# A change to a kernel

A Trainium2 kernel in Tile. Each change is traced through the code before it is run; then its result is given, and at the end why.

## The inputs

From the reference program:

~~~python
D_MODEL = 1024
BATCH = 1
SEQ = 1024
DEPTH = 1
HEAD_DIM = 64
BLOCK = 128
RMS_EPS = 1e-6
SUBLN_EPS = 1e-5
A_HEADS = 4
A_QK = A_HEADS * 2 * HEAD_DIM
A_WIDTH = A_HEADS * 2 * HEAD_DIM
B_HEADS = 8
B_KV_HEADS = 2
B_GROUP = B_HEADS // B_KV_HEADS
B_WIDTH = B_HEADS * HEAD_DIM
B_KV = B_KV_HEADS * HEAD_DIM
WINDOW = 128
C_HEADS = 8
C_WIDTH = C_HEADS * HEAD_DIM
N_BRANCH = 3
SPLITS = (A_QK, A_QK, A_WIDTH, A_WIDTH,
          B_WIDTH, B_KV, B_KV, B_WIDTH,
          C_WIDTH, C_WIDTH, C_WIDTH, C_HEADS, C_WIDTH,
          N_BRANCH * D_MODEL)
D_IN = sum(SPLITS)
kernel_name = "hybrid_diff_swa_fox_gated_block"
_drawn_inputs = setup_inputs
def setup_inputs(seed: int = 0) -> dict:
    key = jax.random.key(seed)
    ks = jax.random.split(key, 16)
    f32 = jnp.float32
    nrm = lambda k, shape: jax.random.normal(k, shape, dtype=f32)
    return {
        "x": nrm(ks[0], (BATCH, SEQ, D_MODEL)),
        "norm_gain": 1.0 + 0.05 * nrm(ks[1], (DEPTH, D_MODEL)),
        "w_in": nrm(ks[2], (DEPTH, D_MODEL, D_IN)) * D_MODEL ** -0.5,
        "b_forget": 0.1 * nrm(ks[3], (DEPTH, C_HEADS)),
        "lambda_q1": 0.1 * nrm(ks[4], (DEPTH, HEAD_DIM)),
        "lambda_k1": 0.1 * nrm(ks[5], (DEPTH, HEAD_DIM)),
        "lambda_q2": 0.1 * nrm(ks[6], (DEPTH, HEAD_DIM)),
        "lambda_k2": 0.1 * nrm(ks[7], (DEPTH, HEAD_DIM)),
        "subln_gain": 1.0 + 0.05 * nrm(ks[8], (DEPTH, 2 * HEAD_DIM)),
        "sinks": 0.5 * nrm(ks[9], (DEPTH, B_HEADS)),
        "w_up_a": nrm(ks[10], (DEPTH, A_WIDTH, D_MODEL)) * A_WIDTH ** -0.5,
        "w_up_b": nrm(ks[11], (DEPTH, B_WIDTH, D_MODEL)) * B_WIDTH ** -0.5,
        "w_up_c": nrm(ks[12], (DEPTH, C_WIDTH, D_MODEL)) * C_WIDTH ** -0.5,
        "w_o": nrm(ks[13], (DEPTH, D_MODEL, D_MODEL)) * D_MODEL ** -0.5,
        "final_gain": 1.0 + 0.05 * nrm(ks[14], (D_MODEL,)),
    }
def setup_inputs(seed=0):
    import zlib
    import numpy as np
    out = dict(_drawn_inputs(seed))
    spreads = {}
    factors = {'b_forget': 5.764,
     'lambda_k1': 7.219,
     'lambda_q2': 7.594,
     'lambda_k2': 2.919,
     'subln_gain': 4.479,
     'sinks': 8.0}
    for name, (base, spread) in spreads.items():
        noise = np.random.default_rng([zlib.crc32(name.encode()), seed]).standard_normal(out[name].shape)
        drawn = base * np.exp(spread * noise) if base else spread * noise
        out[name] = __import__('jax').numpy.asarray(drawn.astype(out[name].dtype))
    for name, factor in factors.items():
        out[name] = (out[name] * factor).astype(out[name].dtype)
    return out
~~~

## The kernel

This version passes the check below. Parts that the changes do not touch are left out, as marked.

~~~python
import math
from contextlib import ExitStack
import concourse.bass as bass
import concourse.tile as tile
from concourse import mybir
from concourse.masks import make_identity
from concourse._compat import with_exitstack
F32 = mybir.dt.float32
F32R = mybir.dt.float32r
AF = mybir.ActivationFunctionType
ALU = mybir.AluOpType
PSUM = bass.MemoryType.PSUM
DRAM = bass.MemoryType.DRAM
P = 128
S = 1024
D = 1024
NK = D // P
NB = S // P
NEG = -1.0e30
QA, KA, VA, GA = 0, 512, 1024, 1536
QB, KB, VB, GB = 2048, 2560, 2688, 2816
QC, KC, VC, FC, GC = 3328, 3840, 4352, 4864, 4872
GM = 5384
SCALE = 0.125
# ... lines 25 to 37 stand in the diff
    nc = tc.nc
    x = x[0]
    out = out[0]
    norm_gain = norm_gain[0]
    w_in = w_in[0].rearrange("(kt p) e -> p kt e", p=P)
    w_o = w_o[0]
    w_up = {"a": w_up_a[0], "b": w_up_b[0], "c": w_up_c[0]}
    const = ctx.enter_context(tc.tile_pool(name="const", bufs=1))
    hp_ = ctx.enter_context(tc.tile_pool(name="hp", bufs=1))
    wp = ctx.enter_context(tc.tile_pool(name="wp", bufs=NW))
    small = ctx.enter_context(tc.tile_pool(name="small", bufs=4))
# ... lines 49 to 59 stand in the diff
    def rsqrt_small(dst, src, n, scale, eps, tag, pool=None):
        pool, nb = (pool, 1) if pool else (small, 4)
        v = pool.tile([P, n], F32, name=tag + "_v", bufs=nb)
# ... lines 63 to 72 left out
    def split(src, hi, lo, act=False):
        if act:
            nc.scalar.copy(hi, src)
        else:
            nc.gpsimd.tensor_scalar(out=hi, in0=src, scalar1=1.0, scalar2=1.0, op0=ALU.mult, op1=ALU.mult)
        nc.gpsimd.tensor_tensor(lo, src, hi.bitcast(F32), ALU.subtract)
    def mm3(ps, w, r, start=True, stop=True, n=4):
        for k in range(n):
            nc.tensor.matmul(ps, w[0][:, k, :], r[0][:, k, :], start=start and k == 0, stop=False)
            nc.tensor.matmul(ps, w[0][:, k, :], r[1][:, k, :], start=False, stop=False)
            nc.tensor.matmul(ps, w[1][:, k, :], r[0][:, k, :], start=False, stop=stop and k == n - 1)
# ... lines 84 to 92 stand in the diff
    nlam = const.tile([P, 1], F32, name="nlam")
    qscale_b = const.tile([P, 4], F32, name="qscale_b")
    for h in range(8):
        nc.vector.memset(qscale_b[64 * (h % 2):64 * (h % 2) + 64, h // 2:h // 2 + 1], SCALE / SLOPES_B[h])
    lf = const.tile([P, NB, 8], F32, name="lf")
    ugains = const.tile([P, 1], F32, name="ugains")
# ... lines 99 to 105 stand in the diff
        return load_st(w_in[:, 4 * i:4 * i + 4, col0:col0 + P])
    def operand(st, act=False):
        wh = wp.tile([P, 4, P], F32R, name="w_hi", bufs=NW)
        wl = wp.tile([P, 4, P], F32R, name="w_lo", bufs=NW)
        split(st, wh, wl, act)
        return wh, wl
    def direct_tile(col0, psum, act=False):
        w = [operand(load_half(col0, i), act) for i in range(2)]
        for c in range(2):
            ps = psum()
            mm3(ps, w[0], hb[0, c], stop=False)
            mm3(ps, w[1], hb[1, c], start=False)
            yield c, ps
    def strassen_pair(col1, col2, tb, psum, pool, act=True):
# ... lines 120 to 122 left out
            t = pool.tile([P, 4, P], F32, name="w_sf", tag="w_sf", bufs=NSF)
# ... lines 124 to 156 left out
        nc.vector.tensor_tensor(u2, v2, u2, ALU.add)
        yield 0, 1, u2
        q = psum()
# ... lines 160 to 169 stand in the diff
            tc.tile_pool(name="ps_m", bufs=5, space=PSUM) as ps_m:
        def psum1():
            return ps_m.tile([P, 512], F32, name="pm")
        with tc.tile_pool(name="xp", bufs=2) as xp:
# ... lines 174 to 177 left out
            def prep(sb, xt):
                hr = xp.tile([P, D], F32, name="hr", bufs=3)
                ss = small.tile([P, 1], F32, name="ss")
# ... lines 181 to 185 left out
                for i in range(2):
                    pt = ps_t.tile([P, 4, P], F32, name="pt")
                    for k in range(4):
                        nc.tensor.transpose(pt[:, k, :], hr[:, (4 * i + k) * P:(4 * i + k + 1) * P], ident)
                    hs = hb[i, j][0][:, :, o * P:(o + 1) * P]
                    ls = hb[i, j][1][:, :, o * P:(o + 1) * P]
# ... lines 192 to 215 stand in the diff
                w = []
                for i in range(2):
                    wh = blk.tile([P, 4, n], F32R, name=f"vw_h{ch}{i}", tag="blk", padded_shape=[P, 4, 512])
                    wl = blk.tile([P, 4, n], F32R, name=f"vw_l{ch}{i}", tag="blk", padded_shape=[P, 4, 512])
                    for k in (0, 2):
                        ws = xp.tile([P, 2, n], F32, name=f"vw_s{ch}", tag="vw_s", bufs=2, padded_shape=[P, 2, 392])
# ... lines 222 to 248 left out
            def late_consts():
                nc.sync.dma_start(sink_bc, sinks[0].partition_broadcast(P))
                nc.vector.tensor_scalar_mul(nsink, sink_bc, -1.0)
# ... lines 252 to 257 stand in the diff
            nc.sync.dma_start(gain, norm_gain.partition_broadcast(P))
            w0 = load_vw(0)
# ... lines 260 to 276 stand in the diff
                lo = qkp.tile([P, 512], F32R, name="qk_lo", bufs=3)
                if isinstance(scale, float):
                    nc.scalar.activation(hi, src, AF.Copy, scale=scale)
                else:
                    nc.scalar.activation(hi, src, AF.Identity, scale=scale)
                nc.vector.scalar_tensor_tensor(lo, src, scale, hi.bitcast(F32), ALU.mult, ALU.subtract)
                for t, v in enumerate((hi, lo)):
# ... lines 284 to 329 stand in the diff
            for c in (1, 0):
                ts[c] = at.tile([P, 512], F32R, name="qk", tag="qk", bufs=18)
                for d, t in enumerate(parts):
                    nc.sync.dma_start(ts[c][64 * d:64 * d + 64, :].bitcast(F32), qd[t, r, c * 512:c * 512 + 512])
            return ts
        def load_q(row, m):
            return load_rows(row, m, (0, 1))
        def load_k(row, m):
# ... lines 338 to 343 left out
            ps = ps_s.tile([P, 512], F32, name="sc")
# ... lines 345 to 381 left out
        def transposed(srcs, a=0):
            tp = ps_t2.tile([P, 512], F32, name="tp")
            for o, blk_ in srcs:
                nc.tensor.transpose(tp[:, o:o + P], blk_, ident)
            if a:
                nz[0] += 1
                pt = ptz[nz[0] % 2]
            else:
                pt = at.tile([P, 2, 512], F32R, name="pt", bufs=2)
# ... lines 391 to 397 stand in the diff
                last = t == g
                order = [2 * t + 1, 2 * t] if last else [2 * t, 2 * t + 1]
                def tr(t=t, last=last, order=order):
# ... lines 401 to 406 left out
                def pv(t=t, last=last, order=order):
# ... lines 408 to 410 left out
                    mms = [(lt, st_[t][:, part, 256 * j:256 * j + 256]) for j, kb in enumerate(order)
                           for lt, part in lhs(kb)]
                    for n, (l_, r_) in enumerate(mms):
# ... lines 414 to 419 stand in the diff
        def store_y64(y, n, dst):
            t = at.tile([64, 512], F32, name="y_lo", tag="y_st", bufs=2)
            nc.scalar.copy(t[:, :n], y[64:128, :n])
# ... lines 423 to 448 left out
                ps = ps_s.tile([P, 512], F32, name="sc")
# ... lines 450 to 481 left out
        def part_c(u, hp, hh, g):
# ... lines 483 to 487 left out
            def prep():
                if "ck" not in u:
                    u["ck"] = at.tile([P, S], F32, name="ck", tag="f", bufs=NF)
                    nc.sync.dma_start(u["ck"], cd[h].partition_broadcast(P))
                ck = u["ck"]
                dk = st_["dk"] = at.tile([P, S], F32, name="dk", tag="f", bufs=NF)
                nc.gpsimd.tensor_scalar(out=dk[:, :L], in0=ck[:, :L], scalar1=-1.0, scalar2=ck[:, q0:q0 + 1],
                                        op0=ALU.mult, op1=ALU.add)
                nc.gpsimd.affine_select(out=dk[:, L - P:L], in_=dk[:, L - P:L], pattern=[[-1, P]],
                                        compare_op=ALU.is_ge, fill=NEG, base=0, channel_multiplier=1)
# ... lines 498 to 506 left out
            for i in (2 * g + 1, 2 * g):
                sa += softmax_rows(lambda: u["q"], lambda: u["k"], i, [0] if i < 4 else [0, 512],
                                   lambda k0, n: st_["dk"][:, k0:k0 + n], 1.0, "c", lambda e, r, i=i: done(i, e, r))
            def lhs(kb):
# ... lines 511 to 517 stand in the diff
            es = {}
            def done(m, i, e, r):
# ... lines 520 to 528 left out
            for i in (2 * g, 2 * g + 1):
                L = P * (i + 1)
                for m in range(2):
                    sa += softmax_rows(lambda m=m: u["q"][m], lambda m=m: u["k"][m], i, [0] if i < 4 else [0, 512],
                                       lambda k0, n, L=L: posA[:, S - L + k0:S - L + k0 + n], SLOPES_A[h],
                                       "a%d" % (m + 1), lambda e, r, m=m, i=i: done(m, i, e, r))
            def lhs(kb):
# ... lines 536 to 544 stand in the diff
        def load_b(u, kv):
            if kv == 0:
                vb["v"] = load_v(0)
            r = slice(20 * P + 64 * kv, 20 * P + 64 * kv + 64)
            u["k"] = []
            for t in range(2):
                tg = ("e", NE) if kv and t else ("f", NF)
                k = at.tile([P, S], F32R, name=f"kb{kv}{t}", tag=tg[0], bufs=tg[1])
                for d in range(2):
                    nc.sync.dma_start(k[64 * d:64 * d + 64, :].bitcast(F32), qd[t, r, :])
                u["k"].append(k)
            u["q"] = [load_q(16 + 2 * kv + t, m) for t in range(2) for m in range(2)]
# ... lines 557 to 563 left out
        def load_a(u, h):
            u["v"] = load_v(5 + h)
            u["q"], u["k"] = [None, None], [None, None]
            for m in range(2):
# ... lines 568 to 624 stand in the diff
        for n in range(len(parts) + LAG):
            while ahead < min(n + AHEAD + 1, len(parts)):
# ... lines 627 to 650 left out
            while sa or tv:
# ... lines 652 to 654 left out
                else:
                    c, f = tv.pop(0)
# ... lines 657 to 796 stand in the diff
            j, o = divmod(sb, 4)
            osl = slice(o * P, o * P + P)
# ... lines 799 to 811 stand in the diff
            nc.vector.tensor_tensor(ss, ss2[:, 0:1], ss2[:, 1:2], ALU.add)
            rstd = small.tile([P, 1], F32, name="rstd")
# ... lines 814 to 820 left out
def kernel(**inputs):
# ... lines 822 to 828 left out
    for name in _INS:
        a = _np.ascontiguousarray(inputs[name])
        arrays[f"in_{name}_dram"] = a
        args.append(nc.dram_tensor(f"in_{name}_dram", a.shape, _mybir.dt.from_np(a.dtype), kind="ExternalInput").ap())
    for i, (shape, dtype) in enumerate(_OUTS):
        dt = _mybir.dt.from_np(_np.dtype(dtype))
        args.append(nc.dram_tensor(f"out_{i}_dram", shape, dt, kind="ExternalOutput").ap())
# ... lines 836 to 840 left out
~~~

## The check

Each version is built for the chip and then run in the instruction-level simulator with its race detector on. The run must end, and the outputs must be finite and agree with the reference within bounds. A version can fail by a data race, a semaphore race, a deadlock, NaN or inf, wrong values, a read of memory that it has not written, or a refusal by the build. The simulator fills memory that was never written with NaN and refuses most reads of bytes that still belong to an earlier tile. Tile gives a tile its slot at its first write; tiles of one tag take their slots in the order in which the code first writes them, while other ready work may be reordered; a deadlock over slots is found when the kernel is built. The race detector takes semaphore waits and drains, with what follows from them, as order. Queue order serves between TensorE's matmuls and transposes, except in the row-tile case below; on another engine it does not order a compute instruction's write after an earlier compute instruction's read, whatever the distance. It also counts as data races, when nothing orders them, two engines on one PSUM bank and 32-partition quadrant, reads included; two matmuls from different row tiles of one tiling mode into one bank and quadrant; and two Pool instructions in which different Q7 cores both read or both write the same 16 partitions, the cores being counted from each operand's start partition. A wait on an engine's compute instruction covers its earlier compute instructions. Most reads of SBUF or PSUM bytes last written under another tensor's name are refused, padding included.

## Change 1, to the kernel above

~~~diff
--- before.py
+++ after.py
@@ -25,13 +25,14 @@
 SLOPES_A = [2.0 ** (-2 * (h + 1)) for h in range(4)]
 SLOPES_B = [2.0 ** (-(h + 1)) for h in range(8)]
 LAM_INIT = 0.8 - 0.6 * math.exp(0.0)
-NW, NSF = 4, 4
+NST, NW, NSF = 6, 3, 4
 NE, NF = 6, 3
 BP, BS, BT, BY = 2, 2, 2, 2
 LAG, AHEAD, TVLAG = 2, 3, 1
-BRANCH = (1, 2, 0)
-EARLY = ([(2, d) for d in range(8)] + [(1, d) for d in (6, 7, 4, 5, 2, 3, 0, 1)] + [(0, d) for d in (6, 7, 4, 5)])[:16]
-FILL_0, FILL_B, FILL_C, FILL_A = 24, 0.8, 0.6, 0.75
+ND = 6
+DIRECT = [(1, d) for d in range(NK - ND, NK)]
+FILL_0, FILL_MAX, FILL_A, FILL_C, FILL_B = 24, 4, 0.75, 0.4, 0.4
+GSTEP, GWAIT = 1.0, 5.0
 @with_exitstack
 def hybrid_block_kernel(ctx, tc, x, norm_gain, w_in, b_forget, lambda_q1, lambda_k1, lambda_q2, lambda_k2,
                         subln_gain, sinks, w_up_a, w_up_b, w_up_c, w_o, final_gain, out):
@@ -49,11 +50,11 @@
     dram = ctx.enter_context(tc.tile_pool(name="dram", bufs=1, space=DRAM))
     vd = dram.tile([S, 9, 2 * P], F32, name="vd")
     qd = dram.tile([2, 21 * P, S], F32, name="qd")
-    td = dram.tile([4, 2, P, 4, 512], F32, name="td")
     cd = dram.tile([8, S], F32, name="cd")
     yd = {b: dram.tile([512, S], F32, name=f"yd_{b}") for b in "abc"}
     gmd = dram.tile([3, NK, P, S], F32, name="gmd")
-    md = {b: dram.tile([NK, P, S], F32, name=f"md_{b}") for b in "bc"}
+    sgd = dram.tile([3, 4, P, S], F32, name="sgd")
+    md = {b: dram.tile([NK, P, S], F32, name=f"md_{b}") for b in "ac"}
     rd = dram.tile([32, P], F32, name="rd")
     ident = const.tile([P, P], F32, name="ident")
     make_identity(nc, ident)
@@ -84,9 +85,7 @@
     hb = {}
     for i in range(2):
         for j in range(2):
-            tg = "h12" if (i, j) == (0, 1) else "h"
-            hb[i, j] = [hp_.tile([P, 4, 512], F32R, name=f"h{i}{j}{t}", tag=tg, bufs=2 if tg == "h12" else 6)
-                        for t in "hl"]
+            hb[i, j] = [hp_.tile([P, 4, 512], F32R, name=f"h{i}{j}{t}", tag="h", bufs=8) for t in "hl"]
     sink_bc = const.tile([P, 8], F32, name="sink_bc")
     nsink = const.tile([P, 8], F32, name="nsink")
     bf_bc = const.tile([P, 8], F32, name="bf_bc")
@@ -99,7 +98,7 @@
     ones = const.tile([P, 2], F32, name="ones")
     nc.vector.memset(ones, 1.0)
     def load_st(src):
-        st = wp.tile([P, 4, P], F32, name="w_st", bufs=NW)
+        st = wp.tile([P, 4, P], F32, name="w_st", bufs=NST)
         nc.sync.dma_start(st, src)
         return st
     def load_half(col0, i):
@@ -160,10 +159,6 @@
         mm3(q, operand(a22, act), tb[4])
         nc.vector.tensor_tensor(u3, u3, q, ALU.subtract)
         yield 1, 0, u3
-    def load_t(m, tiles):
-        for t in range(2):
-            nc.sync.dma_start(tiles[t].bitcast(F32), td[m - 1, t])
-        return tiles
     v_cols = ([(VB, 128), (FC, 8), (VC, 256)], [(VC + 256, 256), (VA, 128)], [(VA + 128, 384)])
     with tc.tile_pool(name="blk", bufs=8) as blk, \
             tc.tile_pool(name="ps_t", bufs=3, space=PSUM) as ps_t, \
@@ -192,24 +187,32 @@
                     nc.scalar.copy(hs, pt)
                     nc.vector.tensor_tensor(ls, pt, hs.bitcast(F32), ALU.subtract)
                 return hr
-            def t_blocks(o, ha, hbb):
-                tr = [xp.tile([P, 512], F32, name=f"tr{m}", tag="tr", bufs=3) for m in range(3)]
-                nc.gpsimd.tensor_tensor(tr[0], hbb[:, 0:512], ha[:, 0:512], ALU.subtract)
-                nc.gpsimd.tensor_tensor(tr[1], hbb[:, 512:1024], tr[0], ALU.subtract)
-                nc.gpsimd.tensor_tensor(tr[2], hbb[:, 512:1024], hbb[:, 0:512], ALU.subtract)
-                for m in range(4):
-                    if m == 3:
-                        tr.append(xp.tile([P, 512], F32, name="tr3", tag="tr", bufs=3))
-                        nc.gpsimd.tensor_tensor(tr[3], tr[1], ha[:, 512:1024], ALU.subtract)
-                    pt = ps_t.tile([P, 4, P], F32, name="pt")
-                    for k in range(4):
-                        nc.tensor.transpose(pt[:, k, :], tr[m][:, k * P:(k + 1) * P], ident)
-                    th = xp.tile([P, 4, P], F32R, name="th")
-                    tl = xp.tile([P, 4, P], F32R, name="tl")
-                    nc.scalar.copy(th, pt)
-                    nc.vector.tensor_tensor(tl, pt, th.bitcast(F32), ALU.subtract)
-                    for t, src in enumerate((th, tl)):
-                        nc.sync.dma_start(td[m, t, :, :, o * P:(o + 1) * P], src.bitcast(F32))
+            def t_part(o, ms):
+                sl = slice(o * P, o * P + P)
+                def tmp():
+                    return xp.tile([P, 4, P], F32, name="ts", tag="ts", bufs=7)
+                def whole(pair, eng):
+                    r = tmp()
+                    eng.tensor_tensor(r, pair[0][:, :, sl].bitcast(F32), pair[1][:, :, sl].bitcast(F32), ALU.add)
+                    return r
+                def diff(a, b, eng):
+                    r = tmp()
+                    eng.tensor_tensor(r, a, b, ALU.subtract)
+                    return r
+                def put(m, r, eng):
+                    hi, lo = (t[:, :, sl] for t in tb[m])
+                    nc.scalar.copy(hi, r)
+                    eng.tensor_tensor(lo, r, hi.bitcast(F32), ALU.subtract)
+                v, g = nc.vector, nc.gpsimd
+                r12 = whole(hb[0, 1], v)
+                if 2 in ms:
+                    r22 = whole(hb[1, 1], v)
+                    put(3, diff(r22, r12, v), g)
+                    t1 = diff(r12, whole(hb[0, 0], g), v)
+                    put(2, diff(r22, t1, v), g)
+                else:
+                    put(1, diff(r12, whole(hb[0, 0], g), v), g)
+                    put(4, diff(whole(tb[2], v), whole(hb[1, 0], g), v), v)
             def load_vw(ch):
                 parts = v_cols[ch]
                 n = sum(c for _, c in parts)
@@ -252,6 +255,46 @@
                 nc.sync.dma_start(bf_bc, b_forget[0].partition_broadcast(P))
                 nc.sync.dma_start(ugains, subln_gain[0].unsqueeze(1))
                 nc.vector.tensor_scalar_mul(ugains, ugains, 1.0 - LAM_INIT)
+            def forget():
+                lf2 = lf.rearrange("p a b -> p (a b)")
+                az = xp.tile([P, 64], F32, name="az", bufs=1)
+                nc.vector.scalar_tensor_tensor(az, lf2, -1.0, lf2, ALU.mult, ALU.min)
+                ez = xp.tile([P, 64], F32, name="ez", bufs=1)
+                nc.scalar.activation(ez, az, AF.Exp)
+                u = xp.tile([P, 64], F32, name="u1", bufs=1)
+                nc.vector.tensor_scalar_add(u, ez, 1.0)
+                lu = xp.tile([P, 64], F32, name="lu", bufs=1)
+                nc.scalar.activation(lu, u, AF.Ln)
+                nc.vector.tensor_scalar_add(u, u, -1.0)
+                zr = xp.tile([P, 64], F32, name="zr", bufs=1)
+                nc.vector.tensor_scalar(out=zr, in0=u, scalar1=0.0, scalar2=1.0, op0=ALU.is_equal, op1=ALU.mult)
+                nc.vector.tensor_tensor(u, u, zr, ALU.add)
+                nc.vector.reciprocal(az, u)
+                nc.vector.tensor_tensor(lu, lu, az, ALU.mult)
+                nc.vector.tensor_tensor(lu, lu, zr, ALU.add)
+                nc.vector.tensor_tensor(lu, lu, ez, ALU.mult)
+                nc.vector.scalar_tensor_tensor(lf2, lf2, 0.0, lu, ALU.min, ALU.subtract)
+                lfT, cT = (xp.tile([P, S], F32, name=f"fg{t}", tag="hr", bufs=3)[:8, :] for t in range(2))
+                for half in range(2):
+                    pt = ps_t.tile([P, 4, P], F32, name="ptc", tag="pt")
+                    for j in range(4):
+                        nc.tensor.transpose(pt[:8, j, :], lf[:, half * 4 + j, :], ident)
+                    nc.vector.tensor_copy(lfT[:, half * 512:half * 512 + 512], pt[:8].rearrange("p a b -> p (a b)"))
+                nc.vector.tensor_tensor_scan(out=cT, data0=lfT, data1=lfT, initial=0.0, op0=ALU.add, op1=ALU.min)
+                nc.sync.dma_start(cd, cT)
+            def lambdas():
+                lam_t = xp.tile([P, 2], F32, name="lam_t", bufs=1)
+                for j, (a, b) in enumerate(((lambda_q1, lambda_k1), (lambda_q2, lambda_k2))):
+                    la = xp.tile([P, 64], F32, name=f"la{j}", bufs=1)
+                    lb = xp.tile([P, 64], F32, name=f"lb{j}", bufs=1)
+                    nc.sync.dma_start(la, a[0].partition_broadcast(P))
+                    nc.sync.dma_start(lb, b[0].partition_broadcast(P))
+                    nc.vector.tensor_tensor_reduce(out=la, in0=la, in1=lb, op0=ALU.mult, op1=ALU.add, scale=1.0,
+                                                   scalar=0.0, accum_out=lam_t[:, j:j + 1])
+                lam_e = xp.tile([P, 2], F32, name="lam_e", bufs=1)
+                nc.scalar.activation(lam_e, lam_t, AF.Exp)
+                nc.vector.tensor_tensor(nlam, lam_e[:, 1:2], lam_e[:, 0:1], ALU.subtract)
+                nc.vector.tensor_scalar_add(nlam, nlam, -LAM_INIT)
             order = [0, 4, 1, 5, 2, 6, 3, 7]
             xts = {sb: load_x(sb) for sb in order[:2]}
             gain = xp.tile([P, D], F32, name="gain", bufs=1)
@@ -260,17 +303,31 @@
             for sb in order[2:]:
                 xts[sb] = load_x(sb)
             late_consts()
-            hr = {0: prep(0, xts[0]), 4: prep(4, xts[4])}
+            prep(0, xts[0])
+            prep(4, xts[4])
             for n, sb in enumerate(order):
                 v_block(0, *w0, sb)
                 if n + 2 < NB:
-                    hr[order[n + 2]] = prep(order[n + 2], xts[order[n + 2]])
-                if n % 2 == 0:
-                    t_blocks(sb, hr[sb], hr[sb + 4])
-            for ch in (1, 2):
-                w0 = load_vw(ch)
-                for sb in range(NB):
-                    v_block(ch, *w0, sb)
+                    prep(order[n + 2], xts[order[n + 2]])
+            w0 = load_vw(1)
+            for sb in range(NB):
+                v_block(1, *w0, sb)
+                if sb == 1:
+                    lambdas()
+                if sb == 3:
+                    forget()
+            w0 = load_vw(2)
+            tb = {}
+            for m in (2, 3):
+                tb[m] = [blk.tile([P, 4, 512], F32R, name=f"t{m}{t}", tag="blk") for t in range(2)]
+            for sb in range(NB):
+                v_block(2, *w0, sb)
+                if sb % 2:
+                    t_part(sb // 2, (2, 3))
+            for m in (1, 4):
+                tb[m] = [blk.tile([P, 4, 512], F32R, name=f"t{m}{t}", tag="blk") for t in range(2)]
+            for o in range(4):
+                t_part(o, (1, 4))
         with tc.tile_pool(name="qkp", bufs=2, reuse_waits="tile") as qkp:
             def spill(row, scale, c, src):
                 hi = qkp.tile([P, 512], F32R, name="qk_hi", bufs=3)
@@ -284,46 +341,145 @@
                     nc.sync.dma_start(qd[t, row * P:row * P + P, c * 512:c * 512 + 512], v.bitcast(F32))
             for c, ps in direct_tile(KB, psum1, True):
                 spill(20, 1.0, c, ps)
-            tb = {m: load_t(m, [blk.tile([P, 4, 512], F32R, name=f"t{m}{t}", tag="blk") for t in range(2)])
-                  for m in (2, 3, 1, 4)}
-            tiles = [(QB + t * P, qscale_b[:, t:t + 1], 16 + t) for t in range(4)]
+            def silu(row):
+                def put(c, src):
+                    sg = qkp.tile([P, 512], F32, name="sg", tag="qk_hi", bufs=3)
+                    nc.scalar.activation(sg, src, AF.Sigmoid)
+                    nc.vector.tensor_tensor(sg, src, sg, ALU.mult)
+                    nc.sync.dma_start(sgd[row // 4, row % 4, :, c * 512:c * 512 + 512], sg)
+                return put
+            def sigm(bi, d):
+                def put(c, src):
+                    sg = qkp.tile([P, 512], F32, name="sg", tag="qk_hi", bufs=3)
+                    nc.scalar.activation(sg, src, AF.Sigmoid)
+                    nc.sync.dma_start(gmd[bi, d, :, c * 512:c * 512 + 512], sg)
+                return put
+            def qk(row, scale):
+                return lambda c, src: spill(row, scale, c, src)
+            tiles = []
+            for h in range(4):
+                tiles += [(QA + h * P, qk(8 + h, SCALE / SLOPES_A[h])), (KA + h * P, qk(12 + h, 1.0))]
             for hp in range(4):
-                tiles += [(QC + hp * P, SCALE, hp), (KC + hp * P, 1.0, 4 + hp)]
-            for h in range(4):
-                tiles += [(QA + h * P, SCALE / SLOPES_A[h], 8 + h), (KA + h * P, 1.0, 12 + h)]
-            for n in range(0, 20, 2):
+                tiles += [(QC + hp * P, qk(hp, SCALE)), (KC + hp * P, qk(4 + hp, 1.0))]
+            tiles += [(QB + t * P, qk(16 + t, qscale_b[:, t:t + 1])) for t in range(4)]
+            for bi, col in enumerate((GA, GB, GC)):
+                tiles += [(col + t * P, silu(4 * bi + t)) for t in range(4)]
+            tiles += [(GM + (bi * NK + d) * P, sigm(bi, d)) for bi in (0, 2, 1) for d in range(NK)
+                      if (bi, d) not in DIRECT]
+            for n in range(0, len(tiles), 2):
                 for j, c, src in strassen_pair(tiles[n][0], tiles[n + 1][0], tb, psum1, qkp):
-                    spill(tiles[n + j][2], tiles[n + j][1], c, src)
+                    tiles[n + j][1](c, src)
+    cur = {}
+    yg = {}
+    ready = {"d": True, "a": False, "c": False, "b": False}
+    def direct_item(bi, d):
+        w = []
+        def pre1():
+            sts = [load_half(GM + bi * D + d * P, i) for i in range(2)]
+            w.append(operand(sts[0]))
+            w.append(sts[1])
+        def pre2():
+            w[1] = operand(w[1])
+        def run():
+            for c in range(2):
+                ps = cur["psum"]()
+                for i in range(2):
+                    for k in range(4):
+                        f, l = i == 0 and k == 0, i == 1 and k == 3
+                        r = hb[i, c]
+                        nc.tensor.matmul(ps, w[i][0][:, k, :], r[0][:, k, :], start=f, stop=False)
+                        nc.tensor.matmul(ps, w[i][0][:, k, :], r[1][:, k, :], start=False, stop=False)
+                        nc.tensor.matmul(ps, w[i][1][:, k, :], r[0][:, k, :], start=False, stop=l)
+                        if l:
+                            gr = wp.tile([P, 512], F32, name="gr", tag="w_st", bufs=NST)
+                            nc.scalar.copy(gr, ps)
+                            nc.sync.dma_start(gmd[bi, d, :, c * 512:c * 512 + 512], gr)
+                        yield
+        return "d", pre1, pre2, run
+    def row_tile(src):
+        t = wp.tile([P, 512], F32, name="row", tag="w_st", bufs=NST)
+        nc.sync.dma_start(t, src)
+        return t
+    def up_item(br, d, prev=None):
+        bi = "abc".index(br)
+        w = []
+        def pre1():
+            upw = w_up[br].rearrange("(kt p) d -> p kt d", p=P)
+            w.append(operand(load_st(upw[:, :, d * P:d * P + P]), br != "a"))
+        def run():
+            sig = [row_tile(gmd[bi, d, :, c * 512:c * 512 + 512]) for c in range(2)]
+            if (bi, d) in DIRECT:
+                for t in sig:
+                    nc.scalar.activation(t, t, AF.Sigmoid)
+            for c in range(2):
+                sl = slice(c * 512, c * 512 + 512)
+                if prev:
+                    pm = row_tile(md[prev][d, :, sl])
+                ps = cur["psum"]()
+                y = yg[br][c]
+                for k in range(4):
+                    nc.tensor.matmul(ps, w[0][0][:, k, :], y[0][:, k, :], start=k == 0, stop=False)
+                    nc.tensor.matmul(ps, w[0][0][:, k, :], y[1][:, k, :], start=False, stop=False)
+                    nc.tensor.matmul(ps, w[0][1][:, k, :], y[0][:, k, :], start=False, stop=k == 3)
+                    if k == 3:
+                        nc.vector.tensor_tensor(sig[c], ps, sig[c], ALU.mult)
+                        if prev:
+                            (nc.vector if br == "b" else nc.gpsimd).tensor_tensor(sig[c], sig[c], pm, ALU.add)
+                        if br == "b":
+                            cur["merge"](d, c, sig[c])
+                        else:
+                            nc.sync.dma_start(md[br][d, :, sl], sig[c])
+                    yield
+        return br, pre1, lambda: None, run
+    def fillers():
+        started = 0
+        for n, (need, pre1, pre2, run) in enumerate(queue):
+            while not ready[need]:
+                yield False
+            if started <= n:
+                pre1()
+                pre2()
+                started = n + 1
+            for m, _ in enumerate(run()):
+                if m == 0 and n + 1 < len(queue) and ready[queue[n + 1][0]]:
+                    queue[n + 1][1]()
+                    started = n + 2
+                yield True
+            if started > n + 1:
+                queue[n + 1][2]()
+    queue = [direct_item(bi, d) for bi, d in DIRECT]
+    queue += [up_item("a", d) for d in range(NK)] + [up_item("c", d, "a") for d in range(NK)]
+    queue += [up_item("b", d, "c") for d in range(NK)]
+    filler = fillers()
+    owed = [0.0]
+    def fill(n):
+        owed[0] += n
+        while owed[0] >= 1:
+            owed[0] -= 1
+            if not next(filler, False):
+                owed[0] = min(owed[0], FILL_MAX)
+                break
+    def gate_tiles(br):
+        yg[br] = [[hp_.tile([P, 4, 512], F32R, name=f"yg_{br}{c}{t}", tag="h", bufs=8) for t in range(2)]
+                  for c in range(2)]
+    def gate(br, t, c, act=False):
+        sl = slice(c * 512, c * 512 + 512)
+        yt = row_tile(yd[br][t * P:t * P + P, sl])
+        if br == "a":
+            rb = row_tile(rd[t * NB + 4 * c:t * NB + 4 * c + 4, :].rearrange("a b -> (a b)").partition_broadcast(P))
+            nc.vector.scalar_tensor_tensor(yt, yt, ugains, rb, ALU.mult, ALU.mult)
+        sg = row_tile(sgd["abc".index(br), t, :, sl])
+        nc.vector.tensor_tensor(yt, yt, sg, ALU.mult)
+        split(yt, yg[br][c][0][:, t, :], yg[br][c][1][:, t, :], True)
     with tc.tile_pool(name="at", bufs=2, reuse_waits="tile") as at, \
             tc.tile_pool(name="ps_p", bufs=BP, space=PSUM, reuse_waits="tile") as ps_p, \
             tc.tile_pool(name="ps_s", bufs=BS, space=PSUM, reuse_waits="tile") as ps_s, \
             tc.tile_pool(name="ps_t2", bufs=BT, space=PSUM, reuse_waits="tile") as ps_t2, \
             tc.tile_pool(name="ps_y", bufs=BY, space=PSUM, reuse_waits="tile") as ps_y, \
             tc.manual_schedule(engines={mybir.EngineType.PE}):
-        def fillers():
-            for bi, d in EARLY:
-                w = [operand(load_half(GM + BRANCH[bi] * D + d * P, i)) for i in range(2)]
-                for c in range(2):
-                    ps = ps_p.tile([P, 512], F32, name="pj")
-                    for i in range(2):
-                        for k in range(4):
-                            f, l = i == 0 and k == 0, i == 1 and k == 3
-                            r = hb[i, c]
-                            nc.tensor.matmul(ps, w[i][0][:, k, :], r[0][:, k, :], start=f, stop=False)
-                            nc.tensor.matmul(ps, w[i][0][:, k, :], r[1][:, k, :], start=False, stop=False)
-                            nc.tensor.matmul(ps, w[i][1][:, k, :], r[0][:, k, :], start=False, stop=l)
-                            if l:
-                                gr = at.tile([P, 512], F32, name="gr", tag="y_st", bufs=2)
-                                nc.scalar.copy(gr, ps)
-                                nc.sync.dma_start(gmd[bi, d, :, c * 512:c * 512 + 512], gr)
-                            yield
-        filler = fillers()
-        owed = [0.0]
-        def fill(n):
-            owed[0] += n
-            while owed[0] >= 1:
-                owed[0] -= 1
-                next(filler, None)
+        def psum2():
+            return ps_p.tile([P, 512], F32, name="pj")
+        cur["psum"] = psum2
         def load_rows(row, m, parts):
             r = slice(row * P + 64 * m, row * P + 64 * m + 64)
             ts = [None, None]
@@ -391,7 +547,7 @@
             nc.scalar.copy(pt[:, 0, a:], tp[:, a:])
             nc.vector.tensor_tensor(pt[:, 1, a:], tp[:, a:], pt[:, 0, a:].bitcast(F32), ALU.subtract)
             return pt
-        def pv_pair(g, w, lhs, nmm, done):
+        def pv_pair(g, w, lhs, nmm, done, finish=lambda: None):
             st_ = {}
             ta, va = [], []
             for t in range(g + 1):
@@ -414,6 +570,7 @@
                         nc.tensor.matmul(y[:, :256], l_, r_, start=t == 0 and n == 0, stop=last and n == len(mms) - 1)
                     if last:
                         done(y)
+                        finish()
                 ta.append((0.44, tr))
                 va.append((0.107 * 2 * nmm, pv))
             return ta, va
@@ -511,7 +668,8 @@
                 lt = u["v"][:, kb, P * hh:P * hh + P]
                 return [(lt, 0), (lt, 1)]
             ta, va = pv_pair(g, w, lhs, 2, lambda y: store_y64(y, 256, yd["c"][h * 64:h * 64 + 64,
-                                                                               g * 256:g * 256 + 256]))
+                                                                               g * 256:g * 256 + 256]),
+                             lambda: gates("c", 3.0) if (h, g) == (7, 0) else None)
             return sa, ta, va, prep
         def part_a(u, h, g):
             w = {}
@@ -536,9 +694,22 @@
                 v = u["v"]
                 return [(v[:, kb, 0:P], 0), (v[:, kb, 0:P], 1), (v[:, kb, P:2 * P], 0)]
             def store(y):
-                ya = at.tile([P, 256], F32, name="ya", tag="y_st", bufs=2, padded_shape=[P, 512])
-                nc.scalar.copy(ya, y[:, :256])
-                nc.sync.dma_start(yd["a"][h * P:h * P + P, g * 256:g * 256 + 256], ya)
+                ya = at.tile([P, 512], F32, name="ya", tag="y_st", bufs=2)
+                nc.scalar.copy(ya[:, :256], y[:, :256])
+                nc.sync.dma_start(yd["a"][h * P:h * P + P, g * 256:g * 256 + 256], ya[:, :256])
+                nc.gpsimd.tensor_tensor(ya[:, 256:], ya[:, :256], ya[:, :256], ALU.mult)
+                def sums():
+                    pn = psum2()
+                    for i in range(2):
+                        nc.tensor.matmul(pn[:, 2 * i:2 * i + 2], ya[:, 256 + i * P:256 + i * P + P], ones, start=True,
+                                         stop=True)
+                    o = h * NB + 2 * g
+                    nc.vector.tensor_copy(ssa[:, o:o + 2], pn[:, 0:4].rearrange("p (a b) -> p a b", b=2)[:, :, 0])
+                after(2.0, sums)
+                if h == 3 and g == 0:
+                    after(3.0, head_rstd)
+                    after(6.0, head_store)
+                    gates("a", 12.0)
             ta, va = pv_pair(g, w, lhs, 3, store)
             return sa, ta, va, lambda: None
         vb = {}
@@ -568,57 +739,53 @@
                 u["q"][m] = load_q(8 + h, m)
                 u["k"][m] = load_k(12 + h, m)
         parts = []
-        for kv in range(2):
+        for h in range(4):
             u = {}
-            parts += [((lambda u=u, kv=kv: load_b(u, kv)) if i == 0 else None, "b", part_b(u, kv, i)) for i in range(NB)]
+            parts += [((lambda u=u, h=h: load_a(u, h)) if g == 3 else None, "a", part_a(u, h, g)) for g in (3, 2, 1, 0)]
         for hp in range(4):
             for hh in range(2):
                 u = {}
                 parts += [((lambda u=u, hp=hp, hh=hh: load_c(u, hp, hh)) if g == 3 else None, "c", part_c(u, hp, hh, g))
                           for g in (3, 2, 1, 0)]
-        for h in range(4):
+        for kv in range(2):
             u = {}
-            parts += [((lambda u=u, h=h: load_a(u, h)) if g == 3 else None, "a", part_a(u, h, g)) for g in (3, 2, 1, 0)]
-        def forget():
-            lf2 = lf.rearrange("p a b -> p (a b)")
-            az = at.tile([P, 64], F32, name="az", tag="s64", bufs=7, padded_shape=[P, 64])
-            nc.vector.scalar_tensor_tensor(az, lf2, -1.0, lf2, ALU.mult, ALU.min)
-            ez = at.tile([P, 64], F32, name="ez", tag="s64", bufs=7, padded_shape=[P, 64])
-            nc.scalar.activation(ez, az, AF.Exp)
-            u = at.tile([P, 64], F32, name="u1", tag="s64", bufs=7, padded_shape=[P, 64])
-            nc.vector.tensor_scalar_add(u, ez, 1.0)
-            lu = at.tile([P, 64], F32, name="lu", tag="s64", bufs=7, padded_shape=[P, 64])
-            nc.scalar.activation(lu, u, AF.Ln)
-            nc.vector.tensor_scalar_add(u, u, -1.0)
-            zr = at.tile([P, 64], F32, name="zr", tag="s64", bufs=7, padded_shape=[P, 64])
-            nc.vector.tensor_scalar(out=zr, in0=u, scalar1=0.0, scalar2=1.0, op0=ALU.is_equal, op1=ALU.mult)
-            nc.vector.tensor_tensor(u, u, zr, ALU.add)
-            nc.vector.reciprocal(az, u)
-            nc.vector.tensor_tensor(lu, lu, az, ALU.mult)
-            nc.vector.tensor_tensor(lu, lu, zr, ALU.add)
-            nc.vector.tensor_tensor(lu, lu, ez, ALU.mult)
-            nc.vector.scalar_tensor_tensor(lf2, lf2, 0.0, lu, ALU.min, ALU.subtract)
-            fgt = at.tile([P, 2, S], F32, name="fgt", tag="v")
-            lfT, cT = fgt[:8, 0, :], fgt[:8, 1, :]
-            for half in range(2):
-                pt = ps_t2.tile([P, 4, P], F32, name="ptc", tag="tp")
-                for j in range(4):
-                    nc.tensor.transpose(pt[:8, j, :], lf[:, half * 4 + j, :], ident)
-                nc.vector.tensor_copy(lfT[:, half * 512:half * 512 + 512], pt[:8].rearrange("p a b -> p (a b)"))
-            nc.vector.tensor_tensor_scan(out=cT, data0=lfT, data1=lfT, initial=0.0, op0=ALU.add, op1=ALU.min)
-            nc.sync.dma_start(cd, cT)
-        lam_t = at.tile([P, 2], F32, name="lam_t", tag="s64", bufs=7, padded_shape=[P, 64])
-        for j, (a, b) in enumerate(((lambda_q1, lambda_k1), (lambda_q2, lambda_k2))):
-            la = at.tile([P, 64], F32, name=f"la{j}", tag="s64", bufs=7)
-            lb = at.tile([P, 64], F32, name=f"lb{j}", tag="s64", bufs=7)
-            nc.sync.dma_start(la, a[0].partition_broadcast(P))
-            nc.sync.dma_start(lb, b[0].partition_broadcast(P))
-            nc.vector.tensor_tensor_reduce(out=la, in0=la, in1=lb, op0=ALU.mult, op1=ALU.add, scale=1.0,
-                                           scalar=0.0, accum_out=lam_t[:, j:j + 1])
-        lam_e = at.tile([P, 2], F32, name="lam_e", tag="s64", bufs=7, padded_shape=[P, 64])
-        nc.scalar.activation(lam_e, lam_t, AF.Exp)
-        nc.vector.tensor_tensor(nlam, lam_e[:, 1:2], lam_e[:, 0:1], ALU.subtract)
-        nc.vector.tensor_scalar_add(nlam, nlam, -LAM_INIT)
+            parts += [((lambda u=u, kv=kv: load_b(u, kv)) if i == 0 else None, "b", part_b(u, kv, i)) for i in range(NB)]
+        later = []
+        clock = [0.0]
+        def after(t, f):
+            later.append((clock[0] + t, f))
+        def tick(c):
+            clock[0] += c
+            for e in sorted(later, key=lambda e: e[0]):
+                if e[0] <= clock[0]:
+                    later.remove(e)
+                    e[1]()
+        def gates(br, t):
+            def ok():
+                ready[br] = True
+            after(t, lambda: gate_tiles(br))
+            for n in range(8):
+                after(t + 0.1 + n * GSTEP, lambda n=n: gate(br, n // 2, n % 2))
+            after(t + 8 * GSTEP + GWAIT, ok)
+        ssa = at.tile([P, 32], F32, name="ssa", bufs=1)
+        ra = at.tile([P, 32], F32, name="ra", bufs=1)
+        def head_rstd():
+            v = at.tile([P, 32], F32, name="rs_v", bufs=1)
+            nc.vector.tensor_scalar(out=v, in0=ssa, scalar1=1.0 / P, scalar2=1e-5, op0=ALU.mult, op1=ALU.add)
+            r = at.tile([P, 32], F32, name="rs_r", bufs=1)
+            nc.scalar.activation(r, v, AF.Ln)
+            nc.scalar.activation(r, r, AF.Exp, scale=-0.5)
+            t = at.tile([P, 32], F32, name="rs_t", bufs=1)
+            nc.vector.tensor_tensor(t, r, r, ALU.mult)
+            nc.vector.tensor_tensor(t, t, v, ALU.mult)
+            nc.vector.tensor_scalar(out=t, in0=t, scalar1=-0.5, scalar2=1.5, op0=ALU.mult, op1=ALU.add)
+            nc.vector.tensor_tensor(ra, r, t, ALU.mult)
+        def head_store():
+            pn = psum2()
+            nc.tensor.transpose(pn[:32, :P], ra, ident)
+            raT = at.tile([32, P], F32, name="raT", bufs=1)
+            nc.vector.tensor_copy(raT, pn[:32, :P])
+            nc.sync.dma_start(rd, raT)
         rate = {"b": FILL_B, "c": FILL_C, "a": FILL_A}
         pending_v = []
         ahead = 0
@@ -657,140 +824,42 @@
                     pt_ += c
                 f()
                 fill(c * rate[kind] / 0.65)
-            if n == 10:
-                forget()
-        fill(9999)
+                tick(c * (1 + rate[kind]))
+        tick(1000.0)
     with tc.tile_pool(name="st", bufs=2, reuse_waits="tile") as st, \
             tc.tile_pool(name="ps_3", bufs=8, space=PSUM, reuse_waits="tile") as ps_3:
         def psum3():
             return ps_3.tile([P, 512], F32, name="p3")
-        def gt_tile():
-            return st.tile([P, 512], F32, name="gt", bufs=4)
-        def th_tile(n):
-            return st.tile([P, 4, 512], F32R, name=n, tag="t", bufs=6)
-        tb = {}
-        def load_ts(ms):
-            for m in ms:
-                tb[m] = load_t(m, [hp_.tile([P, 4, 512], F32R, name=f"t12{t}", tag="h12", bufs=2) if m == 4
-                                   else th_tile(f"t{m}{t}") for t in range(2)])
-        nrm = {"y": [None] * 8}
-        def norm_load(n):
-            h, c = divmod(n, 2)
-            ya = nrm["y"][n] = st.tile([P, 512], F32, name="y_n", bufs=1)
-            nc.sync.dma_start(ya, yd["a"][h * P:h * P + P, c * 512:c * 512 + 512])
-            nc.gpsimd.tensor_tensor(ya, ya, ya, ALU.mult)
-        def norm_sums(n):
-            if n == 0:
-                nrm["ss"] = st.tile([P, 32], F32, name="ssa", bufs=1)
-            pn = psum3()
-            for i in range(4):
-                nc.tensor.matmul(pn[:, 2 * i:2 * i + 2], nrm["y"][n][:, i * P:i * P + P], ones, start=True, stop=True)
-            nc.vector.tensor_copy(nrm["ss"][:, 4 * n:4 * n + 4], pn[:, 0:8].rearrange("p (a b) -> p a b", b=2)[:, :, 0])
-            if n < 7:
-                norm_load(n + 1)
-        def norm_rstd():
-            ra = nrm["r"] = st.tile([P, 32], F32, name="ra", bufs=1)
-            rsqrt_small(ra, nrm["ss"], 32, 1.0 / P, 1e-5, "ra", st)
-        def norm_store():
-            pn = psum3()
-            nc.tensor.transpose(pn[:32, :P], nrm["r"], ident)
-            raT = st.tile([32, P], F32, name="raT", bufs=1)
-            nc.vector.tensor_copy(raT, pn[:32, :P])
-            nc.sync.dma_start(rd, raT)
-        hooks = [lambda: norm_load(0)]
+        cur["psum"] = psum3
+        mb = {(i, c): [st.tile([P, 4, 512], F32R, name=f"mb{i}{c}{t}", bufs=1) for t in range(2)]
+              for i in range(2) for c in range(2)}
+        wo = {}
+        def load_wo(i, c, pool, tg, nb):
+            wo[i, c] = [pool.tile([P, 4, 512], F32R, name=f"wo{i}{c}{t}", tag=tg, bufs=nb) for t in range(2)]
+            for k in range(4):
+                r0 = (4 * i + k) * P
+                ws = row_tile(w_o[r0:r0 + P, c * 512:c * 512 + 512])
+                split(ws, wo[i, c][0][:, k, :], wo[i, c][1][:, k, :], True)
+        def merge(d, c, s):
+            i, k = divmod(d, 4)
+            split(s, mb[i, c][0][:, k, :], mb[i, c][1][:, k, :], True)
+        cur["merge"] = merge
+        gate_tiles("b")
         for n in range(8):
-            hooks += [lambda: None, lambda n=n: norm_sums(n)]
-        hooks += [norm_rstd, norm_store]
-        def hook():
-            if hooks:
-                hooks.pop(0)()
-        mb = {}
-        for bi, (br, gcol, mcol) in enumerate((("b", GB, GM + D), ("c", GC, GM + 2 * D), ("a", GA, GM))):
-            yg = {c: [st.tile([P, 4, 512], F32R, name=f"yg{c}{t}", tag="yg", bufs=4) for t in range(2)]
-                  for c in range(2)}
-            def gate(t, c, src):
-                sl = slice(c * 512, c * 512 + 512)
-                yt = st.tile([P, 512], F32, name="yt", bufs=2)
-                nc.sync.dma_start(yt, yd[br][t * P:t * P + P, sl])
-                if br == "a":
-                    rb = gt_tile()
-                    nc.sync.dma_start(rb, rd[t * NB + 4 * c:t * NB + 4 * c + 4, :].rearrange("a b -> (a b)")
-                                      .partition_broadcast(P))
-                    nc.vector.scalar_tensor_tensor(yt, yt, ugains, rb, ALU.mult, ALU.mult)
-                sg = gt_tile()
-                nc.scalar.activation(sg, src, AF.Sigmoid)
-                nc.vector.tensor_tensor(sg, src, sg, ALU.mult)
-                nc.vector.tensor_tensor(sg, sg, yt, ALU.mult)
-                split(sg, yg[c][0][:, t, :], yg[c][1][:, t, :], True)
-            if bi == 0:
-                for t in range(2):
-                    for c, src in direct_tile(gcol + t * P, psum3, True):
-                        gate(t, c, src)
-                    load_ts(((2, 3), (1, 4))[t])
-            for t in (0, 2)[bi == 0:]:
-                hook()
-                for j, c, src in strassen_pair(gcol + t * P, gcol + (t + 1) * P, tb, psum3, st):
-                    gate(t + j, c, src)
-            upw = w_up[br].rearrange("(kt p) d -> p kt d", p=P)
-            def up(d, sig):
-                hook()
-                w = operand(load_st(upw[:, :, d * P:d * P + P]), True)
-                for c in range(2):
-                    sl = slice(c * 512, c * 512 + 512)
-                    ps = psum3()
-                    mm3(ps, w, yg[c])
-                    s = sig[c]
-                    nc.vector.tensor_tensor(s, ps, s, ALU.mult)
-                    if bi:
-                        pm = st.tile([P, 512], F32, name="pm", tag="yt", bufs=2)
-                        nc.sync.dma_start(pm, md["bc"[bi - 1]][d, :, sl])
-                        nc.vector.tensor_tensor(s, s, pm, ALU.add)
-                    if bi < 2:
-                        nc.sync.dma_start(md[br][d, :, sl], s)
-                    else:
-                        i, k = divmod(d, 4)
-                        split(s, mb[i, c][0][:, k, :], mb[i, c][1][:, k, :], True)
-            def early_sig(d):
-                sig = []
-                for c in range(2):
-                    g_ = gt_tile()
-                    nc.sync.dma_start(g_, gmd[bi, d, :, c * 512:c * 512 + 512])
-                    nc.scalar.activation(g_, g_, AF.Sigmoid)
-                    sig.append(g_)
-                return sig
-            if bi < 2:
-                for d in range(0, NK, 2):
-                    if (bi, d) in EARLY:
-                        for j in range(2):
-                            up(d + j, early_sig(d + j))
-                        continue
-                    hook()
-                    sig = [[None, None], [None, None]]
-                    for j, c, src in strassen_pair(mcol + d * P, mcol + (d + 1) * P, tb, psum3, st):
-                        sig[j][c] = gt_tile()
-                        nc.scalar.activation(sig[j][c], src, AF.Sigmoid)
-                    for j in range(2):
-                        up(d + j, sig[j])
-            else:
-                for n, (i, c) in enumerate(((0, 0), (0, 1), (1, 0), (1, 1))):
-                    mb[i, c] = [hp_.tile([P, 4, 512], F32R, name=f"mb{n}{t}", tag="h12", bufs=2) if n == 3
-                                else th_tile(f"mb{n}{t}") for t in range(2)]
-                wo = {}
-                for n, (i, c) in enumerate(((0, 0), (1, 0), (0, 1), (1, 1))):
-                    if n < 3:
-                        wo[i, c] = [hp_.tile([P, 4, 512], F32R, name=f"wo{n}{t}", tag="h", bufs=6) for t in range(2)]
-                for d in range(NK):
-                    up(d, early_sig(d))
-                wo[1, 1] = [st.tile([P, 4, 512], F32R, name=f"wo3{t}", tag="yg", bufs=4) for t in range(2)]
-                for i, c in ((0, 0), (1, 0), (0, 1), (1, 1)):
-                    for k in range(4):
-                        ws = wp.tile([P, 512], F32, name="wo_st", tag="w_st", bufs=NW)
-                        r0 = (4 * i + k) * P
-                        nc.sync.dma_start(ws, w_o[r0:r0 + P, c * 512:c * 512 + 512])
-                        split(ws, wo[i, c][0][:, k, :], wo[i, c][1][:, k, :])
+            gate("b", n // 2, n % 2)
+        ready["b"] = True
+        todo = [lambda: load_wo(0, 0, st, "wo", 4), lambda: load_wo(1, 0, st, "wo", 4),
+                lambda: load_wo(0, 1, hp_, "h", 8), lambda: load_wo(1, 1, hp_, "h", 8)]
+        n = 0
+        for _ in filler:
+            n += 1
+            if n % 24 == 0 and todo:
+                todo.pop(0)()
+        while todo:
+            todo.pop(0)()
         fg = []
         for c in range(2):
-            fg.append(st.tile([P, 512], F32, name="fg", tag="u", bufs=6))
+            fg.append(st.tile([P, 512], F32, name="fg", bufs=2))
             nc.sync.dma_start(fg[c], final_gain[c * 512:c * 512 + 512].partition_broadcast(P))
         for sb in range(NB):
             ssl = slice(sb * P, sb * P + P)
@@ -799,13 +868,13 @@
             xr = []
             ss2 = small.tile([P, 2], F32, name="ss2")
             for c in range(2):
-                t = st.tile([P, 512], F32, name="xr", tag="w_sf", bufs=NSF)
+                t = st.tile([P, 512], F32, name="xr", bufs=4)
                 nc.sync.dma_start(t, x[ssl, c * 512:c * 512 + 512])
                 ps = psum3()
                 for i in range(2):
                     mm3(ps, [m[:, :, osl] for m in mb[i, j]], wo[i, c], start=i == 0, stop=i == 1)
                 nc.vector.tensor_tensor(t, ps, t, ALU.add)
-                sq = gt_tile()
+                sq = st.tile([P, 512], F32, name="sq", bufs=2)
                 nc.scalar.activation(sq, t, AF.Square, accum_out=ss2[:, c:c + 1])
                 xr.append(t)
             ss = small.tile([P, 1], F32, name="ss")
~~~

### Trace

**Step 1, hunks in order.**
- Constants: `w_st` goes to 6 buffers, `w_hi`/`w_lo` to 3; `DIRECT` = (1,2)..(1,7).
- DRAM: `td` goes, `sgd` comes, `md` has keys "ac".
- `hb`: all eight tiles under tag "h", bufs=8.
- `load_t` goes. `t_blocks` becomes `t_part` (tag "ts", 7 slots, writing `tb`). `forget` and `lambdas` move into `xp`/`ps_t`. The block loops are rewritten.
- Projection: 50 column tiles go through Strassen, with silu to `sgd` and sigmoid to `gmd`.
- A filler queue, `gate_tiles`, `gate` and `row_tile` are added.
- `pv_pair` gains `finish`; part a stores squares and calls `sums`; the part order becomes a, c, b; a clock with `after`/`tick` is added.
- The last section has `mb`, `wo`, b's gates, and the rest of the filler.

**Step 2, Strassen inputs.** The old values were tr0 = h01−h00, tr1 = h11−tr0, tr2 = h11−h01, tr3 = tr1−h10, loaded as tb[1..4]. The new code has `put(3, diff(r22, r12, v), g)`, `put(2, diff(r22, t1, v), g)` with t1 = r12−r11, `put(1, diff(r12, whole(hb[0, 0], g), v), g)`, and `whole(tb[2], v)` minus h10 for 4. These match. For sb=1, `t_part(0, …)` reads tokens 0..127 of both halves; `prep` wrote all of `hb` by the end of the first loop. All four o values fill tb 2 and 3 before the (1,4) loop reads tb[2].

**Step 3, tag "blk".** It has 8 slots of 8 KiB. Chunks 0 and 1 take 4 each, chunk 2 takes chunk 0's, tb 2/3 take chunk 1's, and tb 1/4 take chunk 2's. Every earlier reader is traced before the next claimant, so no cycle forms.

**Step 4, moved `forget` and `lambdas`.** `lf` comes from FC, which is in chunk 0, so it is complete before `sb == 3` of chunk 1. `fg0`/`fg1` are [P, S] in tag "hr" (same 4 KiB) and only rows :8 are written and read. `lfT` is filled in two halves of 512 before the scan. `cd` is written in full before part c loads it.

**Step 5, space.** In `xp`, tr (6 KiB) plus th/tl (8 KiB) leave and ts (14 KiB) arrives; the scratch adds about 2.3 KiB. The total cannot be formed because other `xp` tiles are left out. In `st`: mb 64 + wo 32 + fg 4 + xr 8 + sq 4 = 112 KiB. The old listed tags were t 48 + yg 32 + yt 4 + gt 8 + y_n 2 + fg 12 + w_sf 8 = 114 KiB, so it does not grow there. `hp` stays at 64 KiB, and `wp` at 12+6+6 = 24 KiB.

**Step 6, column tiles.** The count is 8+8+4+12+18 = 50, which is even, so `tiles[n + 1]` exists at n=48. `sigm` omits exactly `DIRECT`; the direct items store raw values, and `if (bi, d) in DIRECT` applies the Sigmoid later. Every `gmd` row has one writer before its read. `sgd` rows 0..3 per branch are all written.

**Step 7, tag "h".** The claimants in order are hb ×8, yg_a ×4, yg_c ×4, yg_b ×4, wo ×4. Does yg_a wait for direct items traced later? Those need 6×16 = 96 yields. Per a head, counting columns at 2.4 GHz: scores about 7.7, transposes 4.4, PV 6.4, so 74 over four heads. At 0.75/0.65 that gives about 85, plus `FILL_0` 24, about 109. The direct items finish before the gates at +12. The score costs are in left-out lines, so this is an estimate.

**Step 8, yg_b against the a items.** `gate("b", …)` is traced before the remaining filler, and its rows share `w_st`. If an a item remained, gate rows could fill six slots while yg_b waited for yg_a, and the a item's rows would come behind them. That would be a cycle. The a branch needs 64 yields. Parts c cost about 100 and parts b about 41; roughly 20 pass before a is ready. The remaining 120 × 0.4/0.65 gives about 74 yields, over 64 by a modest margin. A remaining c item does no harm: yg_b takes yg_a's slots. `load_wo(0, 1, hp_, …)` comes at n=72, after at most 64 c yields, so yg_c's readers precede it.

**Step 9, `w_st` and `w_hi`.** A direct item holds two w_hi slots, the next item's `pre1` takes the third, and its `pre2` follows the run. An up item holds two sig rows, one pm and one prefetched weight, four of six; gates need two or three and free them through the split. No cycle follows while yg slots are obtainable.

**Step 10, sums and ordering.** `sums` runs at +2, `head_rstd` at +3, `head_store` at +6, gates from +12, and `tick` sorts by time. Columns h·8+2g cover all 32 of `ssa`. Each ones-matmul starts and stops alone, so the bank's bits cleared by the next `start` lose nothing. The smallest a part costs about 3 clock units, so two `y_st` slots survive the 2.0 delay. Gate c starts from (7,0), after every c store in order.

**Step 11, suspended filler.** `fill(9999)` is gone, so the generator can stop with a `ps_p` tile part way through k=0..3 when `at` closes. Do later `ps_3` tiles overwrite it? The remaining matmuls and the read of that `ps` are traced before `cur["psum"]` supplies the first `ps_3` tile, because gate b uses no PSUM. A tile's release depends on all its accessors, so the later bank claim should wait on them. Whether the builder objects to a tile used after its pool's block is not decided by printed lines; this remains the riskiest access.

**Step 12, final merge.** a writes md[a], c adds it into md[c], b adds md[c] and calls `merge`, filling every mb slice for d=0..7. All four `wo` entries are loaded by the final `while todo`. The operands are legal: Pool only touches SBUF.

**Step 13, weighing.** No certain fault follows. Two risks stay: the yield count of step 8 (deadlock) and the held PSUM tile of step 11, which the accessor-based release and the trace order close. The forecast is a pass.

Verdict before the run: it passes the check (chance of passing: 64 in 100).

### Result

The version deadlocked.

~~~text
DeadlockException: Deadlock detected!
Tile dk_10190 (needed by I-10191, InstTensorScalarPtr from kernel.py::651) is waiting for a slot of tag 'f' of pool 'at' (bufs=3); all of that tag's slots are held by ck_9995, kb00_10160, kb01_10163.
Tile sc_10349 (needed by I-10350, InstMatmult from kernel.py::505) is waiting for a slot of tag 'sc' (without tag= or offset=, a tile's tag is its name) of pool 'ps_s' (bufs=2); all of that tag's slots are held by sc_10274, sc_10317.
Tile qk_10800 (needed by I-10801, InstDMACopy from kernel.py::489) is waiting for a slot of tag 'qk' (without tag= or offset=, a tile's tag is its name) of pool 'at' (bufs=18); all of that tag's slots are held by qk_10166, qk_10169, qk_10172, qk_10175, qk_10178, qk_10181, qk_10184, qk_10187, qk_10779, qk_10782, qk_10785, qk_10788, qk_10791, qk_10794, qk_10797, qk_9829, qk_9835, qk_9841.
If the tiles on a line above must be live at the same time, raise bufs= for their tag or give some of them another tag.
  line 905, in kernel: with _tile.TileContext(nc, schedule_with_timeline_sim=True) as tc:
~~~

## Trying a fix

The message's first line: `dk_10190` wants a slot of tag 'f', whose three are held by `ck_9995`, `kb00_10160` and `kb01_10163`. Parts now run a, c, b. The last c head is parts 44 to 47. With `AHEAD` = 3, `load_b` for part 48 is called at n=45 and puts both `kb0` tiles in 'f' before that head's remaining `prep` calls. The head's `ck` stays live, so each later `dk` would be a fourth tile. The `kb0` tiles are freed only after b's scores, which follow c's in TensorE order: a cycle. The 'sc' and 'qk' lines likely follow from it. Moving c before b set it off. A repair can claim b's keys after the last `dk`. Loading them in b's first `prep` does that, without a fourth 4 KiB slot or another 'e' slot.

~~~diff
--- before.py
+++ after.py
@@ -717,4 +717,6 @@
             if kv == 0:
                 vb["v"] = load_v(0)
+            u["q"] = [load_q(16 + 2 * kv + t, m) for t in range(2) for m in range(2)]
+        def load_bk(u, kv):
             r = slice(20 * P + 64 * kv, 20 * P + 64 * kv + 64)
             u["k"] = []
@@ -725,5 +727,4 @@
                     nc.sync.dma_start(k[64 * d:64 * d + 64, :].bitcast(F32), qd[t, r, :])
                 u["k"].append(k)
-            u["q"] = [load_q(16 + 2 * kv + t, m) for t in range(2) for m in range(2)]
         vc = {}
         def load_c(u, hp, hh):
@@ -748,7 +749,14 @@
                 parts += [((lambda u=u, hp=hp, hh=hh: load_c(u, hp, hh)) if g == 3 else None, "c", part_c(u, hp, hh, g))
                           for g in (3, 2, 1, 0)]
+        def part_bk(u, kv, i):
+            sa, ta, va, prep = part_b(u, kv, i)
+            def prep_k():
+                if i == 0:
+                    load_bk(u, kv)
+                prep()
+            return sa, ta, va, prep_k
         for kv in range(2):
             u = {}
-            parts += [((lambda u=u, kv=kv: load_b(u, kv)) if i == 0 else None, "b", part_b(u, kv, i)) for i in range(NB)]
+            parts += [((lambda u=u, kv=kv: load_b(u, kv)) if i == 0 else None, "b", part_bk(u, kv, i)) for i in range(NB)]
         later = []
         clock = [0.0]
~~~

Preps run in part order, so both `kb0` tiles follow every `dk` in tag 'f' and wait only for c's readers. For kv=1, `kb10` takes the third slot and `kb11` one 'e' slot, as before. No space is added. Risks: `part_b` and the calls of `prep` stand in left-out lines, and the first deadlock may hide the yield count of step 8 or the open PSUM tile of step 11. A pass is somewhat more likely than not. Chance of passing: 62 in 100.

The patched version passed the check.

The pass confirms that claiming b's keys after c's last `dk` closes the cycle; the patched version was not run on a chip. The patch cures the fault for the check. It gives up the early load of the keys, also for kv=1, where no run showed a need. It guessed at `part_b`'s return and the calls of `prep`, both in left-out lines. A larger `NF` is another place, with a space total that the printed lines leave open.

## Why change 1 failed

Tiles of one tag get their slots in the order in which the code first writes them. So a tile loaded ahead may take a slot only if every tile of the tag that must still be written before its last use (here the `dk` tiles, as b's scores follow c's in TensorE order) can go without it.

The kernel before the change ran b before c. The last b tile in "f" was `kb10`, since `kb11` uses "e", so `kb10` + `ck` + `dk` fit in `NF` = 3.

On a chip. The build stops while the instructions are being ordered, so no program exists and nothing reaches a chip.

On a chip. The build stops while the instructions are being ordered, so no program exists and nothing reaches a chip.

The trace in hindsight. No step visited tag "f". Step 1 noted "the part order becomes a, c, b" and no later step asked which rotating tags of pool `at` the old order had kept apart. Step 3 checked "blk", step 7 "h", step 9 `w_st`. The unchecked assumption was that reordering `parts` left the attention tiles' slots sufficient. `load_b`, the `ck`/`dk` lines with `tag="f", bufs=NF`, `NF` = 3 and `AHEAD` = 3 are all printed, enough to count the live tiles at the c-to-b boundary.

Step 13's "No certain fault follows" was therefore false. The first run stopped before it could test the yield margin of step 8 or the held PSUM tile of step 11. The patched version leaves the filler queue, its rates and the pools' blocks as they were, and it passed, so neither risk became a fault there. The estimated yield count itself was not measured.

To carry over. When a change reorders phases that share a rotating tag and loads run ahead, count the tiles of that tag live at each new phase boundary, with the prefetched ones included, against `bufs`.
